# Modulated retention and differential attention block with product-key expert retrieval

A Trainium2 kernel in raw Bass, and a series of changes to it. Each change is traced through the code, then its result is given.

The kernel normalises and modulates 512 tokens, mixes them through eight retention and eight differential attention heads, and then routes each token to experts by product keys. One SBUF tensor, arena, holds most large buffers as views, and other tensors are placed by address over parts of it and reused from phase to phase. In the expert layer the first token tile gathers expert rows by indirect DMA, while the other three tiles stream all expert rows in 128 blocks through two-slot rings, with operands split into high and low parts for TensorE. The sync engine issues the streaming loads and stores, ScalarE makes the high parts and evacuates PSUM, VectorE makes the low parts and weights, and GpSimd issues the gathers. Named semaphores order the engines and the DMAs against each other; several, such as w_rdy and g_out, receive a head start from VectorE before the dense phase begins.

## The inputs

The reference program's inputs, by name, type and shape:

~~~text
x_prompt: float32 [1, 256, 2048]
x_sample: float32 [1, 256, 2048]
c_prompt: float32 [1, 2048]
c_sample: float32 [1, 2048]
ada_w: float32 [1, 2048, 12288]
ada_b: float32 [1, 12288]
mix_pre_w: float32 [1, 2048]
mix_post_w: float32 [1, 2048]
ffn_pre_w: float32 [1, 2048]
ffn_post_w: float32 [1, 2048]
w_in: float32 [1, 2048, 7168]
w_out: float32 [1, 2048, 2048]
ret_decay_fwd: float32 [1, 8]
ret_decay_bwd: float32 [1, 8]
ret_gn_w: float32 [1, 1024]
diff_lambda_q1: float32 [1, 64]
diff_lambda_k1: float32 [1, 64]
diff_lambda_q2: float32 [1, 64]
diff_lambda_k2: float32 [1, 64]
diff_subln_w: float32 [1, 128]
peer_w_query: float32 [1, 2048, 2048]
peer_sub_keys: float32 [1, 8, 2, 128, 128]
peer_u: float32 [1, 16384, 2048]
peer_v: float32 [1, 16384, 2048]
~~~

## The kernel

This version passes the check below. Parts that the changes do not touch are left out, as marked.

~~~python
import math
import numpy as np
P = 128
D = 2048
KD = D // P
SEQ = 256
GROUPS = 2
TPG = SEQ // P
NT = GROUPS * TPG
T = NT * P
HEADS = 8
DQK = 64
MODS = 6
NB = 512
ADA_BLOCKS = MODS * D // NB
EPS = 1e-6
LAM_INIT = 0.8 - 0.6 * math.exp(-0.3 * 0)
PEER_HEADS = 8
NKEYS = 128
TOPK = 16
SLOTS = PEER_HEADS * TOPK
WOC = 256
RSQRT_MAGIC = 0x5F3759DF
LOWEST = -3.0e38
GATHERED = 1
DT = NT - GATHERED
ND = DT * P
RING = 4
HALF = D // 2
PAIRS = NKEYS // 2
def build_program(nc, x, ct, ada_w, ada_b, rows, w_t, w_v, w_o, w_q, keys_t, decay, lams, post1, pre2, post2,
                  u_t, u_tab, v_tab, ident_c, dist_c, alibi_c, iota_c, out, mod_d, g_d, w_d):
    import concourse.bass as bass
    from concourse import mybir
    from contextlib import ExitStack
    f32, i32, u32, f32r = mybir.dt.float32, mybir.dt.int32, mybir.dt.uint32, mybir.dt.float32r
    ALU, ACT, AX = mybir.AluOpType, mybir.ActivationFunctionType, mybir.AxisListType.X
    ds = bass.ds
    with ExitStack() as ctx:
        def sbuf(name, shape, dtype=f32):
            return ctx.enter_context(nc.sbuf_tensor("sb_" + name, shape, dtype))
        def semaphore(name):
            return ctx.enter_context(nc.semaphore(name))
        base = (nc.sbuf_base + 31) // 32 * 32
        sizes = [NT * D, NT * D, NT * D, 14336]
        arena = sbuf("arena", [P, sum(sizes)])
        X0, H0, M0, W0 = (sum(sizes[:n]) for n in range(4))
        big_x, big_h, big_m, big_w = (arena[:, a:a + n] for a, n in zip((X0, H0, M0, W0), sizes))
        small = sbuf("small", [P, 11264])
        def placed(name, at, shape, dtype=f32):
            return nc.alloc_sbuf_tensor_at("sb_" + name, shape, dtype, offset=base + 4 * at)
        def rounded(name, at, shape):
            return placed(name, at, shape, f32r)
        ident = sbuf("ident", [P, P])
        cols = sbuf("cols", [P, 96])
        tiny = sbuf("tiny", [P, 512])
        x_sb = big_x[:, :].rearrange("p (t d) -> p t d", t=NT)
        h_t = big_h[:, :].rearrange("p (k t) -> p k t", k=KD)
        o_sb = big_h[:, :].rearrange("p (t d) -> p t d", t=NT)
        mix_t = big_m[:, :].rearrange("p (k t) -> p k t", k=KD)
        slab_t = big_w[:, 0:8192].rearrange("p (k c) -> p k c", k=KD)
        slab_v = big_w[:, 8192:14336].rearrange("p (k c) -> p k c", k=KD)
        def carver(arena):
            at = [0]
            def take(n):
                at[0] += n
                assert at[0] <= arena.shape[1], at[0]
                return arena[:, at[0] - n:at[0]]
            return take
        take = carver(small)
        k_t, q_t, dk_t, dq_t = (take(T) for _ in range(4))
        vd = take(NT * 2 * P).rearrange("p (t m c) -> p t m c", t=NT, m=2)
        e_g = take(NT * P).rearrange("p (t c) -> p t c", t=NT)
        gate = take(NT * P).rearrange("p (t c) -> p t c", t=NT)
        dist = take(2 * 384).rearrange("p (s u) -> p s u", s=2)
        decay_log = take(384)
        decay_tab = take(384)
        ret_p = take(GROUPS * 512).rearrange("p (g s t) -> p g s t", g=GROUPS, s=TPG)
        soft = take(4 * 512).rearrange("p (u m k) -> p u m k", u=4, m=2)
        attn = take(4 * SEQ).rearrange("p (u k) -> p u k", u=4)
        attn_t = take(4 * SEQ).rearrange("p (u s q) -> p u s q", u=4, s=TPG)
        alibi = take(2 * SEQ).rearrange("p (t k) -> p t k", t=TPG)
        take = carver(small)
        keys_sb = take(2 * PEER_HEADS * NKEYS)
        qt_sb = take(2 * T).rearrange("p (m t) -> p m t", m=2)
        masked = take(NT * 256).rearrange("p (t j) -> p t j", t=NT)
        cand = take(NT * 256).rearrange("p (t j) -> p t j", t=NT)
        onehot = take(NT * 256)
        slot_keys = take(2 * NT * SLOTS).rearrange("p (m t s) -> p m t s", m=2, t=NT)
        eidx = small[:, 8192:8704].bitcast(u32).rearrange("p (t s) -> p t s", t=NT)
        gates = small[:, 8704:9216].rearrange("p (t s) -> p t s", t=NT)
        mod_rows = small[0:GROUPS, 0:3 * NB].rearrange("g (r n) -> g r n", r=3)
        cols_in = small[:, 6 * NB + 256:6 * NB + 384]
        lam_in = small[:, 6 * NB:6 * NB + 4 * DQK].rearrange("p (v d) -> p v d", v=4)
        bias_rows = small[0:GROUPS, 3 * NB:6 * NB].rearrange("g (r n) -> g r n", r=3)
        ada_ring = [big_w[:, 0:8192], big_m[:, :], big_h[:, :]]
        ada_ring = [a.rearrange("p (k n) -> p k n", k=KD) for a in ada_ring]
        wo_ring = [big_w[:, i * KD * WOC:(i + 1) * KD * WOC].rearrange("p (k n) -> p k n", k=KD) for i in range(2)]
        post1_sb, pre2_sb = (big_w[:, i * D:(i + 1) * D] for i in (0, 1))
        gate1_sb, scale2_sb, shift2_sb = (big_w[:, i * D:(i + 1) * D] for i in (4, 5, 6))
        wq_ring = [big_w[:, 4096:8192], big_w[:, 8192:12288]]
        wq_ring = [w.rearrange("p (k n) -> p k n", k=KD) for w in wq_ring]
        h2_t = placed("h2_t", M0, [P, KD, T])
        gather_ring = small[:, 0:RING * D].rearrange("p (r d) -> p r d", r=RING)
        by_slot = small[:, 0:3 * ND].rearrange("p (v n) -> p v n", v=3)
        hot = small[:, 9216:11264].rearrange("p (r v x k) -> p r v x k", r=2, v=2, x=4)
        table_sb = arena[:, H0 + D:H0 + D + NKEYS * P].rearrange("p (i n) -> p i n", i=NKEYS)
        at = H0 + D
        raw_ring = placed("raw_ring", at, [P, 2, D])
        at += 2 * D
        g_ring = arena[:, at:at + 2 * ND].rearrange("p (r n) -> p r n", r=2)
        gelu_sb = arena[:, at + 2 * ND:at + 4 * ND].rearrange("p (r n) -> p r n", r=2)
        w_ring = arena[:, at + 4 * ND:at + 6 * ND].rearrange("p (r n) -> p r n", r=2)
        at += 6 * ND
        raw_hi = rounded("raw_hi", at, [P, 2, D])
        raw_lo = rounded("raw_lo", at + 2 * D, [P, 2, D])
        at = W0 + D
        h2_hi = rounded("h2_hi", at, [P, KD, ND])
        h2_lo = rounded("h2_lo", at + KD * ND, [P, KD, ND])
        wraw_ring = placed("wraw_ring", at, [P, 2, 2, ND])
        w_hi = rounded("w_hi", at + 4 * ND, [P, 2, 2, ND])
        w_lo = rounded("w_lo", at + 8 * ND, [P, 2, 2, ND])
        y_dense = arena[:, at + 12 * ND:at + 12 * ND + DT * D].rearrange("p (t d) -> p t d", t=DT)
        acc = big_h[:, 0:D]
        gate2_sb, post2_sb, out_sb, out2_sb = (small[:, i * D:(i + 1) * D] for i in range(4))
        take = carver(tiny)
        ss_x = take(8)
        rstd_x = take(8)
        nt_a, nt_b, nt_y = take(8), take(8), take(8)
        silu_c = take(2 * KD)
        silu_e = take(2 * KD)
        lg_all = take(2 * HEADS)
        lg_t = [take(2 * HEADS) for _ in range(3)]
        lg_h = take(2)
        lam_dot = take(4)
        lam = take(2)
        bn6 = take(NT * 6).rearrange("p (t s) -> p t s", t=NT)
        mv = take(NT * 2).rearrange("p (t s) -> p t s", t=NT)
        nmax = take(4 * 2).rearrange("p (u m) -> p u m", u=4)
        esum = take(4 * 2).rearrange("p (u m) -> p u m", u=4)
        coef = take(4 * 2).rearrange("p (u m) -> p u m", u=4)
        iota = sbuf("iota", [P, NKEYS])
        iota16 = iota[:, 0:TOPK]
        stage = [take(RING).bitcast(u32) for _ in range(2)]
        hid = take(RING)
        ss_out = take(4)
        dif_ss = take(4)
        sub_w = take(1)
        hid_all = take(SLOTS)
        take = carver(sbuf("ret_out", [P, 8 * P]))
        ret_o = take(NT * P).rearrange("p (t c) -> p t c", t=NT)
        diff_o = take(NT * P).rearrange("p (t c) -> p t c", t=NT)
        take = carver(sbuf("tops", [P, 960]))
        top_v = take(2 * NT * TOPK).rearrange("p (m t k) -> p m t k", m=2, t=NT)
        top_i = take(2 * NT * TOPK).bitcast(u32).rearrange("p (m t k) -> p m t k", m=2, t=NT)
# ... lines 156 to 163 left out
        psum = ctx.enter_context(nc.psum_tensor("ps_all", [P, 8 * NB], f32))
        def bank(i):
            return psum[:, i * NB:(i + 1) * NB]
        names = """consts rows_in x_in cols_in sumsq silu_e silu colsT cols_ev a1_cols lg_e lam_e lg_rdy
# ... lines 168 to 171 left out
            wq_in0 wq_in1 key_in q_mm q_ev sc_mm sc_dve gl_in gl_exp eidx_rdy
            h2_hi h2_lo g_fin bs_t bs_ev g_hot g_mm g_ev g_out ru_in0 ru_in1 rg_in0 rg_in1 raw_hi raw_lo up_mm gelu w_rdy w_out0 w_out1
            h2_ps stage gr_in0 gr_in1 gr_in2 gr_in3 gr_used hid_rdy hid_gelu slot_w
            rv_in0 rv_in1 rw_in0 rw_in1 whi wlo down_mm down_ev acc_sq y y_out fin_in
            dve act spare""".split()
        S = {n: semaphore("s_" + n) for n in names}
        block = ctx.enter_context(nc.Block())
        def wait(eng, name, value):
            if not isinstance(value, int) or value > 0:
                eng.wait_ge(S[name], value)
        def wait_alone(eng, name, value):
            wait(eng, name, value)
            eng.sem_inc(S["spare"], 1)
        PRE1, GN, SUB = 4 * KD, 5 * KD, 5 * KD + HEADS
        MOD_ROWS = 2 * 2 * KD
        def groups_of(unit):
            return unit // TPG, unit % TPG
        @block.sync
        def _(sp):
# ... lines 191 to 196 left out
            def ada_load(n, r):
                sp.dma_start(ada_ring[r], ada_w[ds(n, 1)].rearrange("a p k n -> p (a k) n")).then_inc(S[f"ada_in{r}"], 16)
                sp.dma_start(bias_rows[:, r, :], ada_b[:, ds(n * NB, NB)].partition_broadcast(GROUPS)).then_inc(S[f"ada_in{r}"], 16)
            def mod_store(n, r):
                sp.wait_ge(S["ada_row"], n + 1)
                sp.dma_start(mod_d[:, ds(n * NB, NB)], mod_rows[:, r, :]).then_inc(S[f"mod_out{r}"], 16)
# ... lines 203 to 234 left out
            sp.wait_ge(S["dif_sd"], 4 * (HEADS - 1))
            sp.dma_start(alibi, alibi_c[HEADS - 1]).then_inc(S["alibi_in"], 16)
            def wo_load(n, r):
                sp.dma_start(wo_ring[r], w_o[ds(n, 1)].rearrange("a p k n -> p (a k) n")).then_inc(S[f"wo_in{r}"], 16)
            sp.wait_ge(S["proj"], 8 * HEADS)
            for r in range(2):
                wo_load(r, r)
            def coef_load(g):
                for dst, v in ((gate1_sb, 2), (shift2_sb, 3), (scale2_sb, 4)):
                    sp.dma_start(dst, mod_d[g:g + 1, v * D:(v + 1) * D].partition_broadcast(P)).then_inc(S["coef_in"], 16)
            coef_load(0)
            with sp.Fori(1, D // WOC // 2) as i:
                for r in range(2):
                    sp.wait_ge(S["wo_mm"], (i * 2 + r - 1) * NT)
                    wo_load(i * 2 + r, r)
            sp.wait_ge(S["wo_mm"], D // WOC * NT)
            sp.dma_start(post1_sb, post1.partition_broadcast(P)).then_inc(S["coef_in"], 16)
            sp.dma_start(pre2_sb, pre2.partition_broadcast(P)).then_inc(S["coef_in"], 16)
            sp.dma_start(wq_ring[0], w_q[0]).then_inc(S["wq_in0"], 16)
            sp.dma_start(keys_sb, keys_t).then_inc(S["key_in"], 16)
            sp.wait_ge(S["grp_done"], 1)
            coef_load(1)
            sp.wait_ge(S["grp_done"], 2)
            sp.dma_start(wq_ring[1], w_q[1]).then_inc(S["wq_in1"], 16)
            with sp.Fori(1, PEER_HEADS // 2) as i:
                for r in range(2):
                    sp.wait_ge(S["q_mm"], 2 * (i * 2 + r - 1))
                    sp.dma_start(wq_ring[r], w_q[ds(i * 2 + r, 1)].rearrange("a p k n -> p (a k) n")).then_inc(S[f"wq_in{r}"], 16)
            for t in range(DT):
                sp.wait_ge(S["g_ev"], 32 * (t + 1) + 4)
                sp.dma_start(g_d[:, :, t * P:(t + 1) * P].rearrange("i j n -> j i n"), table_sb).then_inc(S["g_out"], 16)
            sp.wait_ge(S["g_out"], 16 * DT + 1)
            def up_loads(n, r):
                wait(sp, "raw_lo", n - 1)
                sp.dma_start(raw_ring[:, r, :], u_t[ds(n, 1)].rearrange("a p d -> p (a d)")).then_inc(S[f"ru_in{r}"], 16)
                wait(sp, "w_rdy", n + 1)
                sp.dma_start(g_ring[:, r, :], g_d[ds(n, 1)].rearrange("a p n -> p (a n)")).then_inc(S[f"rg_in{r}"], 16)
            def up_store(n, r):
                sp.wait_ge(S["w_rdy"], n + 3)
                sp.dma_start(w_d[ds(n, 1)].rearrange("a p n -> p (a n)"), w_ring[:, r, :]).then_inc(S[f"w_out{r}"], 16)
            for r in range(2):
                up_loads(r, r)
            with sp.Fori(1, NKEYS // 2) as i:
                for r in range(2):
                    up_loads(2 * i + r, r)
                    up_store(2 * i + r - 2, r)
            for r in range(2):
                up_store(NKEYS - 2 + r, r)
            for r in range(2):
                sp.wait_ge(S[f"w_out{r}"], 16 * NKEYS // 2)
            def down_loads(half, m, r, n):
                wait(sp, "raw_lo", NKEYS + n - 1)
                v = v_tab[ds(m * 2 * P, 2 * P), ds(half * HALF, HALF)].rearrange("(e p) d -> p e d", e=2)
                sp.dma_start(raw_ring[:, r, :].rearrange("p (e d) -> p e d", e=2), v).then_inc(S[f"rv_in{r}"], 16)
                wait(sp, "wlo", n - 1)
                sp.dma_start(wraw_ring[:, r, :, :], w_d[ds(2 * m, 2)].rearrange("e p n -> p e n")).then_inc(S[f"rw_in{r}"], 16)
            sp.wait_ge(S["up_mm"], NKEYS)
            for r in range(2):
                down_loads(0, r, r, r)
            with sp.Fori(1, PAIRS // 2) as i:
                for r in range(2):
                    down_loads(0, 2 * i + r, r, 2 * i + r)
            with sp.Fori(0, PAIRS // 2) as i:
                for r in range(2):
                    down_loads(1, 2 * i + r, r, PAIRS + 2 * i + r)
            sp.wait_ge(S["gr_used"], 2 * SLOTS + RING)
            sp.dma_start(post2_sb, post2.partition_broadcast(P)).then_inc(S["fin_in"], 16)
            for t in range(NT):
                g = t // TPG
                if t % TPG == 0:
# ... lines 305 to 310 left out
        def _(pe):
            mm = nc.tensor.matmul
            def ada_block(i, r):
                n = i * 3 + r
                wait(pe, f"ada_in{r}", 32 * (i + 1))
                wait(pe, "ada_row", n - 2)
                for k in range(KD):
                    last = mm(bank(r)[0:GROUPS, :], silu_c[:, k * GROUPS:(k + 1) * GROUPS], ada_ring[r][:, k, :],
                              start=k == 0, stop=k == KD - 1)
                last.then_inc(S["ada_mm"], 1)
# ... lines 321 to 331 left out
            for k in range(KD):
                if k >= 4:
                    wait(pe, "xtr_dve" if k % 2 else "xtr_act", (k - 4) // 2 + 1)
                for t in range(NT):
                    last = nc.tensor.transpose(bank(4 + k % 4)[:, t * P:(t + 1) * P],
                                               big_m[:, t * D + k * P:t * D + (k + 1) * P], ident[:, :])
                last.then_inc(S["xtr"], 1)
            def project(h, n):
# ... lines 340 to 354 left out
            def ret_scores(a, g):
                wait(pe, "proj_ev", 8 * a + 2)
                wait(pe, "out_te", 2 * (a - 1) + g + 1)
                for s in range(TPG):
                    last = mm(bank(4 + g)[:, s * SEQ:(s + 1) * SEQ], k_t[:, (g * TPG + s) * P:(g * TPG + s + 1) * P],
                              q_t[:, g * SEQ:(g + 1) * SEQ], start=True, stop=True)
                last.then_inc(S["ret_s"], 1)
# ... lines 362 to 413 left out
                def p(n):
                    if h is not None:
                        project(h, n)
                def step(f, *units):
                    if a is not None:
                        for u in units:
                            f(a, u)
# ... lines 421 to 444 left out
            def wo_block(i, r):
                wait(pe, f"wo_in{r}", 16 * (i + 1))
                wait(pe, "wo_dve" if r else "wo_act", NT * i)
                for t in range(NT):
                    for k in range(KD):
                        last = mm(bank(4 * r + t)[:, 0:WOC], mix_t[:, k, t * P:(t + 1) * P], wo_ring[r][:, k, :],
                                  start=k == 0, stop=k == KD - 1)
                    last.then_inc(S["wo_mm"], 1)
# ... lines 453 to 467 left out
            def route_head(i, r):
                hd = i * 2 + r
                wait(pe, f"wq_in{r}", 16 * (i + 1))
                for m in range(2):
                    wait(pe, "q_ev", 2 * (hd - 1) + m + 1)
                    for k in range(KD):
                        last = mm(bank(m), wq_ring[r][:, k, m * P:(m + 1) * P], h2_t[:, k, :], start=k == 0, stop=k == KD - 1)
                    last.then_inc(S["q_mm"], 1)
                for m in range(2):
# ... lines 477 to 490 left out
            for v, src in enumerate((slot_keys[:, 0], slot_keys[:, 1], gates)):
                for t in range(DT):
                    last = nc.tensor.transpose(bank(4 + v)[:, t * P:(t + 1) * P], src[:, GATHERED + t, :], ident[:, :])
            last.then_inc(S["bs_t"], 1)
            pe.wait_ge(S["bs_ev"], 1)
            with pe.Fori(0, DT * P // 16) as i:
                for s in range(4):
                    n = i * 4 + s
                    wait(pe, "g_hot", n + 1)
                    wait(pe, "g_ev", n + 1)
                    for x in range(4):
                        last = mm(bank(4 + s)[:, x * P:(x + 1) * P], hot[:, s % 2, 1, x, :], hot[:, s % 2, 0, x, :],
                                  start=True, stop=True)
                    last.then_inc(S["g_mm"], 1)
            def split_products(b, parts, start, stop):
                (a_hi, a_lo), (b_hi, b_lo) = parts
                mm(b, a_hi, b_hi, start=start, stop=False)
                mm(b, a_hi, b_lo, start=False, stop=False)
                return mm(b, a_lo, b_hi, start=False, stop=stop)
            pe.wait_ge(S["h2_lo"], 1)
            with pe.Fori(0, NKEYS // 2) as i:
                for r in range(2):
                    n = 2 * i + r
                    wait(pe, "raw_lo", n + 1)
                    wait(pe, "gelu", n + 1)
                    for k in range(KD):
                        e = slice(k * P, (k + 1) * P)
                        last = split_products(bank(4 + r)[:, 0:ND], ((raw_hi[:, r, e], raw_lo[:, r, e]), (h2_hi[:, k, :], h2_lo[:, k, :])),
                                              k == 0, k == KD - 1)
                    last.then_inc(S["up_mm"], 1)
            def down_pair(n, r, first, final):
                wait(pe, "raw_lo", NKEYS + n + 1)
                wait(pe, "wlo", n + 1)
                for e in range(2):
                    start, stop = first and e == 0, final and e == 1
                    for t in range(DT):
                        toks = slice(t * P, (t + 1) * P)
                        hi, lo = w_hi[:, r, e, toks], w_lo[:, r, e, toks]
# ... lines 529 to 534 left out
            for half in range(2):
                if half:
                    pe.wait_ge(S["down_ev"], 2 * DT)
                for r in range(2):
                    down_pair(half * PAIRS + r, r, r == 0, False)
# ... lines 540 to 545 left out
        def _(act):
# ... lines 547 to 567 left out
            def decay_exp(a):
                act.wait_ge(S["dlog"], a + 1)
                wait(act, "ret_pd", 2 * a)
                acti(decay_tab, decay_log, ACT.Exp).then_inc(S["dtab"], 1)
# ... lines 572 to 586 left out
            def soft_exp(a, u):
                wait(act, "dif_m", 4 * a + u // TPG * TPG + 2)
                for m in range(2):
                    last = acti(soft[:, u, m, :], soft[:, u, m, :], ACT.Exp, scale=DQK ** -0.5, bias=nmax[:, u, m:m + 1],
                                accum_out=esum[:, u, m:m + 1])
                last.then_inc(S["dif_e"], 1)
            def attn_evacuate(a, u):
                wait(act, "dif_t", 4 * a + u + 1)
                wait(act, "dif_v", 4 * (a - 1) + u + 1)
                acti(attn_t[:, u, :, :], bank(4 + u % 2)[:, 0:SEQ].rearrange("p (s q) -> p s q", s=TPG), ACT.Copy)\
                    .then_inc(S["dif_te"], 1)
            def dif_square(a, u):
                wait(act, "dif_v", 4 * a + u + 1)
                acti(soft[:, u, 0, 0:P], bank(6 + u % 2)[:, 0:P], ACT.Square, accum_out=dif_ss[:, u:u + 1])\
                    .then_inc(S["dif_sq"], 1)
            def out_evacuate(a, w):
                wait_alone(act, "out_t", 2 * a + w + 1)
                scale = sub_w if w else cols[:, ds(GN + a, 1)]
                acti(mix_t[:, ds(a + w * HEADS, 1), :].rearrange("p a t -> p (a t)"), bank(4 + w), ACT.Copy, scale=scale)\
                    .then_inc(S["out_te"], 1)
            def head_step(h, a):
                def p(*ns):
                    if h is not None:
                        for n in ns:
                            evacuate(h, n)
                def step(f, *units):
                    if a is not None:
                        for u in units:
                            f(a, u)
# ... lines 616 to 635 left out
            def wo_evacuate(i):
                for t in range(NT):
                    wait_alone(act, "wo_mm", (2 * i) * NT + t + 1)
                    acti(o_sb[:, t, ds(2 * i * WOC, WOC)], bank(t)[:, 0:WOC], ACT.Copy).then_inc(S["wo_act"], 1)
# ... lines 640 to 647 left out
            def h2_evacuate(t):
                for kk in range(4):
                    act.wait_ge(S["h2tr"], 4 * t + kk + 1)
                    acti(h2_t[:, 4 * kk:4 * kk + 4, t * P:(t + 1) * P], bank(kk).rearrange("p (j c) -> p j c", j=4), ACT.Copy)\
                        .then_inc(S["h2tr_ev"], 1)
            act.wait_ge(S["o_sq"], NT)
# ... lines 654 to 660 left out
            def query_evacuate(i):
                for r in range(2):
                    for m in range(2):
                        hd = i * 2 + r
                        wait(act, "q_mm", 2 * hd + m + 1)
                        wait(act, "sc_mm", 2 * (hd - 1) + m + 1)
                        acti(qt_sb[:, m, :], bank(m), ACT.Copy).then_inc(S["q_ev"], 1)
            query_evacuate(0)
            with act.Fori(1, PEER_HEADS // 2) as i:
                query_evacuate(i)
            act.wait_ge(S["gl_in"], 1)
            acti(gates, gates, ACT.Exp).then_inc(S["gl_exp"], 1)
            act.wait_ge(S["q_mm"], 2 * PEER_HEADS)
            acti(h2_hi[:, :, :], h2_t[:, :, GATHERED * P:T], ACT.Copy).then_inc(S["h2_hi"], 1)
            act.wait_ge(S["sc_dve"], 2 * PEER_HEADS)
            acti(psum[:, 0:D], o_sb[:, 0, :], ACT.Copy).then_inc(S["h2_ps"], 1)
            act.wait_ge(S["bs_t"], 1)
            acti(by_slot, psum[:, 4 * NB:7 * NB].rearrange("p (v n) -> p v n", v=3)[:, :, 0:ND], ACT.Copy).then_inc(S["bs_ev"], 1)
            act.wait_ge(S["h2_lo"], 1)
            with act.Fori(0, DT) as t:
                with act.Fori(0, P // 16) as q:
                    for s in range(4):
                        n = t * 32 + q * 4 + s
                        if s == 0:
                            wait_alone(act, "g_out", 16 * t + 1)
                        wait_alone(act, "g_mm", n + 3)
                        acti(table_sb[:, :, ds(q * 16 + s * 4, 4)], bank(4 + s).rearrange("p (x i) -> p i x", x=4), ACT.Copy)\
                            .then_inc(S["g_ev"], 1)
            def high_part(n, r, sem, count):
                wait(act, f"{sem}_in{r}", count)
                return acti(raw_hi[:, r, :], raw_ring[:, r, :], ACT.Copy)
            def up_gelu(n, r):
                wait(act, "up_mm", n + 1)
                wait(act, "w_rdy", n + 1)
                acti(gelu_sb[:, r, :], bank(4 + r)[:, 0:ND], ACT.Gelu).then_inc(S["gelu"], 1)
            for r in range(2):
                high_part(r, r, "ru", 16).then_inc(S["raw_hi"], 1)
            with act.Fori(1, NKEYS // 2) as i:
                for r in range(2):
                    n = 2 * i + r
                    wait(act, "up_mm", n - 1)
                    high_part(n, r, "ru", 16 * (i + 1)).then_inc(S["raw_hi"], 1)
                    up_gelu(n - 2, r)
            for r in range(2):
                up_gelu(NKEYS - 2 + r, r)
            act.wait_ge(S["hid_rdy"], SLOTS // RING + 1)
            acti(hid_all, hid_all, ACT.Gelu).then_inc(S["hid_gelu"], 1)
            def down_parts(n, r, uses):
                wait(act, "down_mm", n - 1)
                high_part(n, r, "rv", 16 * (uses + 1)).then_inc(S["raw_hi"], 1)
                wait(act, f"rw_in{r}", 16 * (uses + 1))
                acti(w_hi[:, r, :, :], wraw_ring[:, r, :, :], ACT.Copy).then_inc(S["whi"], 1)
            def down_evacuate(half):
                act.wait_ge(S["down_mm"], (half + 1) * PAIRS)
                for t in range(DT):
                    last = acti(y_dense[:, t, half * HALF:(half + 1) * HALF], psum[:, 2 * t * NB:2 * (t + 1) * NB], ACT.Copy)
                    last.then_inc(S["down_ev"], 2)
            for r in range(2):
                down_parts(r, r, 0)
            with act.Fori(1, PAIRS // 2) as i:
                for r in range(2):
                    down_parts(2 * i + r, r, i)
            for r in range(2):
                down_parts(PAIRS + r, r, PAIRS // 2)
            down_evacuate(0)
# ... lines 726 to 728 left out
            down_evacuate(1)
            act.wait_ge(S["down_ev"], 4 * DT)
            act.wait_ge(S["gr_used"], 2 * SLOTS + RING)
            for t in range(NT):
                wait(act, "acc_sq", t)
                acti(junk, acc if t == 0 else y_dense[:, t - 1, :], ACT.Square, accum_out=ss_out[:, t:t + 1]).then_inc(S["acc_sq"], 1)
        @block.vector
        def _(dve):
            vec = nc.vector
            chain = [0]
            def link(ins):
                chain[0] += 1
                ins.then_inc(S["dve"], 1)
                dve.wait_ge(S["dve"], chain[0])
            class Chain:
                def __init__(self, before, turn, per_turn):
                    self.base, self.n, self.per_turn = turn * per_turn + before, 0, per_turn
                def __call__(self, ins, alone=False):
                    self.n += 1
                    ins.then_inc(S["dve"], 1)
                    (wait_alone if alone else wait)(dve, "dve", self.base + self.n)
                def done(self):
                    assert self.n == self.per_turn, self.n
            def rsqrt(link, out_, v, y, a):
                link(vec.tensor_scalar(a.bitcast(i32), v.bitcast(i32), 1, None, ALU.logical_shift_right))
                link(vec.tensor_scalar(y.bitcast(i32), a.bitcast(i32), -1.0, float(RSQRT_MAGIC), ALU.mult, ALU.add))
                for n in range(4):
                    link(vec.scalar_tensor_tensor(a, y, -0.5, y, ALU.mult, ALU.mult))
                    link(vec.tensor_tensor(a, a, v, ALU.mult))
                    link(vec.scalar_tensor_tensor(out_ if n == 3 else y, a, 1.5, y, ALU.add, ALU.mult))
            RSQRT = 14
# ... lines 760 to 783 left out
            dve.wait_ge(S["lam_e"], 2)
            link(vec.tensor_tensor(lam[:, 0:1], lam_dot[:, 1:2], lam_dot[:, 0:1], ALU.subtract))
            vec.tensor_scalar(lam[:, 0:1], lam[:, 0:1], -LAM_INIT, None, ALU.add).then_inc(S["lg_rdy"], 1)
            dve.wait_ge(S["sumsq"], NT)
            link(vec.tensor_scalar(nt_a[:, 0:NT], ss_x[:, 0:NT], 1.0 / D, EPS, ALU.mult, ALU.add))
            rsqrt(link, rstd_x[:, 0:NT], nt_a[:, 0:NT], nt_y[:, 0:NT], nt_b[:, 0:NT])
            def ada_row(i, r):
                wait(dve, "ada_mm", i * 3 + r + 1)
                wait(dve, f"mod_out{r}", 16 * i)
                vec.tensor_tensor(mod_rows[:, r, :], bank(r)[0:GROUPS, :], bias_rows[:, r, :], ALU.add).then_inc(S["ada_row"], 1)
# ... lines 794 to 798 left out
            for t in range(NT):
                vec.tensor_scalar(big_m[:, t * D:(t + 1) * D], x_sb[:, t, :], rstd_x[:, t:t + 1], None, ALU.mult).then_inc(S["xs"], 1)
            dve.wait_ge(S["cols_ev"], 1)
            link(vec.tensor_scalar(sub_w, cols[:, SUB:SUB + 1], 1.0 - LAM_INIT, None, ALU.mult))
# ... lines 803 to 814 left out
            def decay_logs(a, link):
                wait(dve, "dtab", a)
                dve.sem_inc(S["spare"], 1)
                link(vec.tensor_copy(lg_h, lg_all[:, ds(2 * a, 2)]))
                link(vec.tensor_scalar(decay_log, dist[:, 1, :], lg_h[:, 1:2], None, ALU.mult))
                vec.scalar_tensor_tensor(decay_log, dist[:, 0, :], lg_h[:, 0:1], decay_log, ALU.mult, ALU.add).then_inc(S["dlog"], 1)
            def ret_decay(a, g, link):
                wait(dve, "ret_s", 2 * a + g + 1)
                wait(dve, "dtab", a + 1)
                wait(dve, "ret_v", 2 * (a - 1) + g + 1)
                for s in range(TPG):
                    last = vec.tensor_tensor(ret_p[:, g, s, :], bank(4 + g)[:, s * SEQ:(s + 1) * SEQ],
                                             decay_tab[:, P * (1 - s):P * (1 - s) + SEQ], ALU.mult)
                last.then_inc(S["ret_pd"], 1)
# ... lines 829 to 847 left out
            def ret_norm(a, g, link):
# ... lines 849 to 858 left out
                for tt in range(TPG):
                    t = g * TPG + tt
                    last = vec.tensor_scalar(ret_o[:, t, :], bank(6 + g)[:, tt * P:(tt + 1) * P], mv[:, t, 0:1],
                                             nt_y[:, 4 + tt:5 + tt], ALU.subtract, ALU.mult)
                link(last)
                vec.tensor_tensor(ret_o[:, g * TPG:(g + 1) * TPG, :], ret_o[:, g * TPG:(g + 1) * TPG, :],
# ... lines 865 to 873 left out
            def silu_gate(h, t, link):
                wait(dve, "proj_ev", 8 * h + 5 + t)
                link(vec.tensor_scalar(e_g[:, t, :], e_g[:, t, :], 1.0, None, ALU.add))
                link(vec.reciprocal(e_g[:, t, :], e_g[:, t, :]))
                vec.tensor_tensor(gate[:, t, :], e_g[:, t, :], bank(t)[:, P:2 * P], ALU.mult).then_inc(S["gate"], 1)
            def head_step(h, a, link):
                def step(f, *units):
                    if a is not None:
                        for u in units:
                            f(a, u, link)
                def gates_of(*tiles):
                    if h is not None:
                        for t in tiles:
                            silu_gate(h, t, link)
# ... lines 888 to 898 left out
            def plain(ins, alone=False):
                link(ins)
# ... lines 901 to 903 left out
            PER_HEAD = 4 + 8 + 2 * (3 + RSQRT + 1) + 2 * (1 + RSQRT) + 8 + 2
# ... lines 905 to 949 left out
            def route_head(i, r, link):
# ... lines 951 to 963 left out
                for m in range(2):
                    op, by = (ALU.bitwise_and, TOPK - 1) if m else (ALU.logical_shift_right, 4)
                    link(vec.tensor_scalar(part_u, best_p.rearrange("p t k -> p (t k)"), by, None, op))
                    link(vec.tensor_copy(part_f, part_u))
                    link(vec.tensor_tensor(hot, part_f.rearrange("p (t k) -> p t k", t=NT).unsqueeze(3).to_broadcast(pairs),
                                           iota16.unsqueeze(1).unsqueeze(1).to_broadcast(pairs), ALU.is_equal))
                    link(vec.tensor_tensor(hot, hot, top_if[:, m].unsqueeze(2).to_broadcast(pairs), ALU.mult))
                    link(vec.tensor_reduce(pick[:, m], hot, axis=AX, op=ALU.add))
                link(vec.scalar_tensor_tensor(pair_id.rearrange("p t k -> p (t k)"), pick[:, 0].rearrange("p t k -> p (t k)"),
                                              float(NKEYS), pick[:, 1].rearrange("p t k -> p (t k)"), ALU.mult, ALU.add), alone=True)
                for m in range(2):
                    vec.tensor_copy(slot_keys[:, m, :, ds(hd * TOPK, TOPK)], pick[:, m])
                vec.tensor_copy(eidx[:, :, ds(hd * TOPK, TOPK)], pair_id)
                link(vec.tensor_tensor(gates[:, :, ds(hd * TOPK, TOPK)], best_v, best_v[:, :, 0:1].to_broadcast([P, NT, TOPK]),
                                       ALU.subtract))
            PER_ROUTE = 3 * 3 + 4 + 10 + 1 + 0
            with dve.Fori(0, PEER_HEADS // 2) as i:
                c = Chain(chain[0], i, 2 * PER_ROUTE)
                for r in range(2):
                    route_head(i, r, c)
                c.done()
            chain[0] += PEER_HEADS * PER_ROUTE
            dve.sem_inc(S["gl_in"], 1)
            dve.wait_ge(S["gl_exp"], 1)
            by_head = gates.rearrange("p t (h k) -> p (t h) k", k=TOPK)
            sums = soft_e[:, 0:NT * PEER_HEADS]
            link(vec.tensor_reduce(sums, by_head, axis=AX, op=ALU.add))
            link(vec.reciprocal(sums, sums))
            link(vec.tensor_tensor(by_head, by_head, sums.unsqueeze(2).to_broadcast([P, NT * PEER_HEADS, TOPK]), ALU.mult))
            dve.sem_inc(S["g_fin"], 1)
            dve.wait_ge(S["h2_hi"], 1)
            vec.tensor_tensor(h2_lo[:, :, :], h2_t[:, :, GATHERED * P:T], h2_hi[:, :, :].bitcast(f32), ALU.subtract).then_inc(S["h2_lo"], 1)
            for name, n in (("g_ev", 4), ("g_mm", 2), ("g_out", 1), ("gelu", 2), ("gr_used", RING), ("hid_rdy", 1), ("w_rdy", 2)):
                dve.sem_inc(S[name], n)
            dve.wait_ge(S["bs_ev"], 1)
            with dve.Fori(0, DT * P // 16) as i:
                for s in range(4):
                    wait_alone(dve, "g_mm", i * 4 + s + 1)
                    for x in range(4):
                        tok = [by_slot[:, v, ds(i * 16 + s * 4 + x, 1)] for v in range(3)]
                        vec.tensor_scalar(hot[:, s % 2, 0, x, :], iota[:, :], tok[0], None, ALU.is_equal)
                        last = vec.tensor_scalar(hot[:, s % 2, 1, x, :], iota[:, :], tok[1], tok[2], ALU.is_equal, ALU.mult)
                    last.then_inc(S["g_hot"], 1)
            def low_part(n, r):
                wait(dve, "raw_hi", n + 1)
                vec.tensor_tensor(raw_lo[:, r, :], raw_ring[:, r, :], raw_hi[:, r, :].bitcast(f32), ALU.subtract).then_inc(S["raw_lo"], 1)
            def up_weights(n, r, uses):
                wait(dve, "gelu", n + 3)
                wait(dve, f"rg_in{r}", 16 * (uses + 1))
                wait(dve, f"w_out{r}", 16 * uses)
                vec.tensor_tensor(w_ring[:, r, :], gelu_sb[:, r, :], g_ring[:, r, :], ALU.mult).then_inc(S["w_rdy"], 1)
            def dot(i, j):
                if j == 0:
                    wait_alone(dve, "hid_rdy", i + 1)
                wait(dve, f"gr_in{j}", 16 * (i + 1))
                vec.tensor_tensor_reduce(out=gather_ring[:, j, :], in0=gather_ring[:, j, :], in1=psum[:, 0:D], scale=1.0, scalar=0.0,
                                         op0=ALU.mult, op1=ALU.add, accum_out=hid[:, j:j + 1]).then_inc(S["gr_used"], 1)
            def dots_done(i):
                wait_alone(dve, "gr_used", (i + 2) * RING)
                vec.tensor_copy(hid_all[:, ds(i * RING, RING)], hid).then_inc(S["hid_rdy"], 1)
            dve.wait_ge(S["h2_ps"], 1)
            for r in range(2):
                low_part(r, r)
            for j in range(2):
                dot(0, j)
            for j in range(2, RING):
                low_part(j, j % 2)
                dot(0, j)
                up_weights(j - 2, j % 2, 0)
            dots_done(0)
            with dve.Fori(1, SLOTS // RING) as i:
                for j in range(RING):
                    n = i * RING + j
                    wait(dve, "up_mm", n - 1)
                    low_part(n, j % 2)
# ... lines 1039 to 1046 left out
            def down_low(n, r):
                wait(dve, "down_mm", n - 1)
                low_part(NKEYS + n, r)
                wait(dve, "whi", n + 1)
                vec.tensor_tensor(w_lo[:, r, :, :], wraw_ring[:, r, :, :], w_hi[:, r, :, :].bitcast(f32), ALU.subtract).then_inc(S["wlo"], 1)
            def accumulate(i, j):
                wait(dve, f"gr_in{j}", 16 * (SLOTS // RING + i + 1))
                wait_alone(dve, "gr_used", SLOTS + RING + i * RING + j)
                vec.scalar_tensor_tensor(acc, gather_ring[:, j, :], hid_all[:, ds(i * RING + j, 1)], acc, ALU.mult, ALU.add)\
                    .then_inc(S["gr_used"], 1)
            for j in range(RING):
                down_low(j, j % 2)
                accumulate(0, j)
            with dve.Fori(1, SLOTS // RING) as i:
                for j in range(RING):
                    down_low(i * RING + j, j % 2)
                    accumulate(i, j)
            dve.wait_ge(S["acc_sq"], NT)
# ... lines 1065 to 1076 left out
        def _(pool):
            def gathers(table, before, i, parity):
                nc.gpsimd.tensor_copy(stage[parity], eidx[:, 0, ds(i * RING, RING)]).then_inc(S["stage"], 1)
                wait_alone(pool, "stage", before + i + 1)
                for j in range(RING):
                    wait_alone(pool, "gr_used", (before + i) * RING + j + 1)
                    pool.indirect_dma_start(out=gather_ring[:, j, :], out_offset=None, in_=table,
                                            in_offset=bass.IndirectOffsetOnAxis(ap=stage[parity][:, j:j + 1], axis=0))\
                        .then_inc(S[f"gr_in{j}"], 16)
            pool.wait_ge(S["g_hot"], DT * P // 4)
            for before, table in ((0, u_tab), (SLOTS // RING, v_tab)):
                with pool.Fori(0, SLOTS // RING // 2) as i:
                    for parity in range(2):
                        gathers(table, before, 2 * i + parity, parity)
_INS = ["x", "ct", "ada_w", "ada_b", "rows", "w_t", "w_v", "w_o", "w_q", "keys_t", "decay", "lams", "post1", "pre2", "post2",
        "u_t", "u_tab", "v_tab", "ident", "dist", "alibi", "iota"]
def constants():
# ... lines 1094 to 1100 left out
    return {"ident": np.eye(P, dtype=np.float32), "dist": dist, "alibi": alibi,
            "iota": np.tile(np.arange(NKEYS, dtype=np.float32), (P, 1))}
# ... lines 1103 to 1105 left out
    def heads(*mats):
        return np.stack(mats, 3).transpose(2, 1, 0, 3, 4).reshape(HEADS, P, KD, len(mats) * P)
    def blocks(w, n):
        return w.reshape(KD, P, w.shape[1] // n, n).transpose(2, 1, 0, 3)
# ... lines 1110 to 1127 left out
def kernel(**inputs):
# ... lines 1129 to 1134 left out
    for name in _INS:
        a = np.ascontiguousarray(laid[name])
        arrays[f"in_{name}"] = a
        args.append(nc.dram_tensor(f"in_{name}", a.shape, mybir.dt.from_np(a.dtype), kind="ExternalInput").ap())
    out = nc.dram_tensor("out_0", (T, D), mybir.dt.float32, kind="ExternalOutput").ap()
    mod_d = nc.dram_tensor("mod_scratch", (GROUPS, MODS * D), mybir.dt.float32).ap()
    g_d = nc.dram_tensor("table_scratch", (NKEYS, P, ND), mybir.dt.float32).ap()
    w_d = nc.dram_tensor("weights_scratch", (NKEYS, P, ND), mybir.dt.float32).ap()
# ... lines 1143 to 1146 left out
~~~

## The check

Each version is built for the chip and then run in the instruction-level simulator with its race detector on. The run must end, and the outputs must be finite and agree with the reference within bounds. A version can fail by a data race (a PSUM bank conflict among them), a semaphore race, a deadlock, NaN or inf, wrong values, a read of memory that it has not written, or a refusal by the build. The simulator fills memory that was never written with NaN and refuses most reads of bytes that still belong to an earlier tile.

## Change 1, to the kernel above

~~~diff
--- before.py
+++ after.py
@@ -106,7 +106,7 @@
         hot = small[:, 9216:11264].rearrange("p (r v x k) -> p r v x k", r=2, v=2, x=4)
         table_sb = arena[:, H0 + D:H0 + D + NKEYS * P].rearrange("p (i n) -> p i n", i=NKEYS)
         at = H0 + D
-        raw_ring = placed("raw_ring", at, [P, 2, D])
+        raw_ring = arena[:, at:at + 2 * D].rearrange("p (r d) -> p r d", r=2)
         at += 2 * D
         g_ring = arena[:, at:at + 2 * ND].rearrange("p (r n) -> p r n", r=2)
         gelu_sb = arena[:, at + 2 * ND:at + 4 * ND].rearrange("p (r n) -> p r n", r=2)
@@ -117,7 +117,7 @@
         at = W0 + D
         h2_hi = rounded("h2_hi", at, [P, KD, ND])
         h2_lo = rounded("h2_lo", at + KD * ND, [P, KD, ND])
-        wraw_ring = placed("wraw_ring", at, [P, 2, 2, ND])
+        wraw_ring = arena[:, at:at + 4 * ND].rearrange("p (r e n) -> p r e n", r=2, e=2)
         w_hi = rounded("w_hi", at + 4 * ND, [P, 2, 2, ND])
         w_lo = rounded("w_lo", at + 8 * ND, [P, 2, 2, ND])
         y_dense = arena[:, at + 12 * ND:at + 12 * ND + DT * D].rearrange("p (t d) -> p t d", t=DT)
~~~

The change makes raw_ring and wraw_ring views of arena at the same offsets, where each was a tensor placed over arena under its own name. Two things are to be checked: whether the subtract in low_part may read an arena view while raw_hi and raw_lo are tensors placed inside arena's range, and whether the same holds for wraw_ring, w_hi and w_lo in down_low.

`up_loads` fills `raw_ring` by DMA, `high_part` copies it into `raw_hi`, and `low_part` subtracts `raw_hi` from it into `raw_lo`. The view covers words 10240 to 14336 of each partition, `raw_hi` 16640 to 20736 and `raw_lo` 20736 to 24832, so they share no byte. The load writes the view's bytes as arena and both readers read them as arena, while `raw_hi` is written and read under its own name. `low_part` waits for `raw_hi` at n + 1, and a half is reloaded only at `raw_lo` n - 1, after the subtract two blocks back.

`wraw_ring` covers 26624 to 28160, `w_hi` runs on to 29696 and `w_lo` to 31232, all over the old `h2_hi`. `sp.wait_ge(S["up_mm"], NKEYS)` holds the loads until 128 up products have read `h2_hi`, and the load then makes its bytes arena's. ScalarE waits for `rw_in{r}` before raising `whi`, `down_low` waits for `whi` at n + 1, and the reload waits for `wlo` at n - 1. Each read matches its writer in name and order.

Verdict: it passes the check.

Result: the version passed the check.

## Change 2, to the kernel above

~~~diff
--- before.py
+++ after.py
@@ -263,7 +263,7 @@
             for t in range(DT):
                 sp.wait_ge(S["g_ev"], 32 * (t + 1) + 4)
                 sp.dma_start(g_d[:, :, t * P:(t + 1) * P].rearrange("i j n -> j i n"), table_sb).then_inc(S["g_out"], 16)
-            sp.wait_ge(S["g_out"], 16 * DT + 1)
+            sp.wait_ge(S["g_out"], 16 * DT)
             def up_loads(n, r):
                 wait(sp, "raw_lo", n - 1)
                 sp.dma_start(raw_ring[:, r, :], u_t[ds(n, 1)].rearrange("a p d -> p (a d)")).then_inc(S[f"ru_in{r}"], 16)
~~~

The change lowers the sync engine's wait on g_out, ahead of the up_loads calls, from 16 * DT + 1 to 16 * DT. Two things are to be checked: whether g_out, with the vector engine's own increment counted, reaches 16 * DT only when every store to g_d has fully landed, and whether the first raw_ring load starts only after the last store has read table_sb.

`g_out` receives 1 from VectorE's `("g_out", 1)` and 16 from each of DT = 3 stores, 49 in all. Before filling `table_sb` for t = 2, ScalarE waits for `16 * t + 1` = 33, so the first two stores are complete. The third is issued at `g_ev` = 32 * 3 + 4 = 100, with `g_out` standing at exactly 33. The lowered wait asks for 48, which is 33 + 15.

The Trainium skill's page "DMA: Bandwidth & Descriptors" states that up to 16 engines each add 1 as their own share lands, and that only the full 16 means all data has landed. The wait can therefore pass with one engine's share of the third store still outstanding: a race on the semaphore.

The next step is `up_loads(0, 0)`, whose `raw_lo` threshold is -1, so `wait` emits nothing. Its load fills words 10240 to 12288, the first words of `table_sb`. The `g_ring` load behind it reads `g_d` before its last columns are sure to be there.

Verdict: it fails with a semaphore race.

Result: the version failed with a semaphore race.

~~~text
SemaphoreRace: SP (I-284) waits for semaphore $180 s_g_out >= 48, which can be met part-way through SP (I-282) (incremented it to 49): on hardware the wait may pass before all of it has landed.
~~~

## Change 3, to the kernel above

~~~diff
--- before.py
+++ after.py
@@ -100,7 +100,7 @@
         gate1_sb, scale2_sb, shift2_sb = (big_w[:, i * D:(i + 1) * D] for i in (4, 5, 6))
         wq_ring = [big_w[:, 4096:8192], big_w[:, 8192:12288]]
         wq_ring = [w.rearrange("p (k n) -> p k n", k=KD) for w in wq_ring]
-        h2_t = placed("h2_t", M0, [P, KD, T])
+        h2_t = mix_t
         gather_ring = small[:, 0:RING * D].rearrange("p (r d) -> p r d", r=RING)
         by_slot = small[:, 0:3 * ND].rearrange("p (v n) -> p v n", v=3)
         hot = small[:, 9216:11264].rearrange("p (r v x k) -> p r v x k", r=2, v=2, x=4)
~~~

The change makes h2_t the arena view mix_t, where it was a separate tensor placed at M0 over the same bytes. Two things are to be checked: whether the subtract into h2_lo may read an arena view while h2_lo and h2_hi are tensors placed inside arena's range, and whether the matmuls in route_head read through h2_t exactly what h2_evacuate wrote there.

`h2_evacuate` writes `h2_t` as `mix_t`, words 16384 to 24576 of arena. `h2_hi` covers 26624 to 32768 and `h2_lo` 32768 to 38912, so the placed tensors share no byte with the view. The subtract reads the view under arena, the tensor that wrote it, and reads `h2_hi` under the name ScalarE's copy wrote. `dve.wait_ge(S["h2_hi"], 1)` puts it behind that copy. Both sources belong to the tensor they are read through.

`mix_t` is `big_m` cut as `"p (k t) -> p k t"` with k = 16, so element (k, t) lies at M0 + 512 * k + t, where a placed [P, KD, T] tensor has it. `h2_evacuate` covers k in four groups of four and tokens in four tiles of 128, which is every element `mm(bank(m), wq_ring[r][:, k, m * P:(m + 1) * P], h2_t[:, k, :]` reads.

The next writer of these words is the `table_sb` copy. It waits for `h2_lo`, which follows `h2_hi`, which follows `act.wait_ge(S["q_mm"], 2 * PEER_HEADS)`, so all sixteen query products have read first. The bytes and waits are unchanged.

Verdict: it passes the check.

Result: the version passed the check.

## Change 4, to the kernel above

~~~diff
--- before.py
+++ after.py
@@ -267,10 +267,10 @@
             def up_loads(n, r):
                 wait(sp, "raw_lo", n - 1)
                 sp.dma_start(raw_ring[:, r, :], u_t[ds(n, 1)].rearrange("a p d -> p (a d)")).then_inc(S[f"ru_in{r}"], 16)
-                wait(sp, "w_rdy", n + 1)
+                wait(sp, "w_rdy", n - 1)
                 sp.dma_start(g_ring[:, r, :], g_d[ds(n, 1)].rearrange("a p n -> p (a n)")).then_inc(S[f"rg_in{r}"], 16)
             def up_store(n, r):
-                sp.wait_ge(S["w_rdy"], n + 3)
+                sp.wait_ge(S["w_rdy"], n + 1)
                 sp.dma_start(w_d[ds(n, 1)].rearrange("a p n -> p (a n)"), w_ring[:, r, :]).then_inc(S[f"w_out{r}"], 16)
             for r in range(2):
                 up_loads(r, r)
~~~

The change lowers the w_rdy thresholds by two in up_loads and up_store, and leaves the vector engine's initial increment of w_rdy as it was. Two things are to be checked: whether the g_ring load for n starts only after up_weights for n - 2 has read that half, and whether up_store for n reads w_ring only after up_weights for n has written it.

`w_rdy` starts at 2 from VectorE and gains 1 per `up_weights`, so `up_weights` for n - 2 has run once the count is n + 1. The lowered wait asks for n - 1. At n = 2 that is 1, which the head start alone meets. The other wait ahead of this load is `raw_lo` at 1, which follows `low_part(0, 0)` and so only `ru_in0`; it says nothing of `rg_in0`. The load for n = 2 thus goes into `g_ring[:, 0, :]` with neither the landing of load 0 nor its reader `up_weights(0, 0, 0)` behind it.

The two writes hit the same 384 words. The Trainium skill's DMA page says a later DMA on a queue may finish its write before an earlier one, so sharing the SP queue does not order these two writes. This is a data race between the two loads.

`up_store` carries a second fault: for n = 0 it asks for 1, also met by the head start, so it may read `w_ring[:, 0, :]` before its product is written. In the loop `up_loads(2 * i + r, r)` precedes `up_store(2 * i + r - 2, r)`, so the load is met first.

Verdict: it fails with a data race.

Result: the version failed with a data race.

~~~text
RaceCondition: Single-core race (core 0)
WRITE(sb_arena) without proper synchronization with prior op WRITE(sb_arena) that updates s_rg_in0 to 16, but this WRITE only waited on s_rg_in0 >= 0. Both are SDMA packets (numbered per (queue, engine) ring, over the whole run, in the order their producers registered them): prior is packets on HWDGE queue of SP (qSPDynamicHW) engines 0,1,2,3,4,5,6,7,8,9,10,11,12,13,14,15 (#138 on engine 0); current is packets on HWDGE queue of SP (qSPDynamicHW) engines 0,1,2,3,4,5,6,7,8,9,10,11,12,13,14,15 (#142 on engine 0): same ring (engine 0), but no packet from #138 up to (not including) #142 carries DMB [cut]
[cut]
~~~

## Change 5, to the kernel above

~~~diff
--- before.py
+++ after.py
@@ -691,7 +691,7 @@
                 return acti(raw_hi[:, r, :], raw_ring[:, r, :], ACT.Copy)
             def up_gelu(n, r):
                 wait(act, "up_mm", n + 1)
-                wait(act, "w_rdy", n + 1)
+                wait(act, "w_rdy", n - 1)
                 acti(gelu_sb[:, r, :], bank(4 + r)[:, 0:ND], ACT.Gelu).then_inc(S["gelu"], 1)
             for r in range(2):
                 high_part(r, r, "ru", 16).then_inc(S["raw_hi"], 1)
@@ -993,7 +993,7 @@
             dve.sem_inc(S["g_fin"], 1)
             dve.wait_ge(S["h2_hi"], 1)
             vec.tensor_tensor(h2_lo[:, :, :], h2_t[:, :, GATHERED * P:T], h2_hi[:, :, :].bitcast(f32), ALU.subtract).then_inc(S["h2_lo"], 1)
-            for name, n in (("g_ev", 4), ("g_mm", 2), ("g_out", 1), ("gelu", 2), ("gr_used", RING), ("hid_rdy", 1), ("w_rdy", 2)):
+            for name, n in (("g_ev", 4), ("g_mm", 2), ("g_out", 1), ("gelu", 2), ("gr_used", RING), ("hid_rdy", 1)):
                 dve.sem_inc(S[name], n)
             dve.wait_ge(S["bs_ev"], 1)
             with dve.Fori(0, DT * P // 16) as i:
~~~

The change removes the vector engine's initial increment of w_rdy by two and lowers the w_rdy threshold in up_gelu by two. Two things are to be checked: whether up_gelu for n overwrites gelu_sb only after up_weights for n - 2 has read that half, and whether the w_rdy thresholds in up_loads and up_store can be reached by the up_weights calls that do not depend on them.

Without the head start `w_rdy` counts finished `up_weights` calls only. `up_gelu` for n needs calls 0 to n - 2, which is n - 1 of them, and its threshold is now n - 1. At n = 2 it waits for 1, the call that read half 0, so the `gelu_sb` place holds.

`up_loads` still asks for n + 1. For n = 0 the sync engine issues the first `raw_ring` load and then stops at `wait(sp, "w_rdy", n + 1)` with `w_rdy` 0 against 1. That count must come from `up_weights(0, 0, 0)`, which VectorE issues after `low_part(0, 0)` and `low_part(1, 1)`. The first runs, since `high_part` for block 0 has raised `raw_hi` to 1; the second needs 2. ScalarE's second `high_part` waits for `ru_in1` at 16 and sees 0, because that load is in `up_loads(1, 1)`, behind the sync engine's stop. Sync waits for VectorE, VectorE for ScalarE, ScalarE for sync.

`up_store` has the same fault, asking for 3 at n = 0 where its own product brings 1, but the sync engine stops before reaching it.

Verdict: it deadlocks.

Result: the version deadlocked.

~~~text
DeadlockException: Deadlock detected!
simulate(): machine quiescent with 7 timeline(s) still parked — deadlock:
  Core 0: SP waits for DVE, DVE waits for ACT, ACT waits for SP.
  The program has branches, so an instruction said to be still to come may never run.
  Core 0: SP is stuck at I-286 (DMACopy, kernel.py:271): s_w_rdy (Sem189) is 0 and must be >= 1. DVE I-5561 (TensorTensor, kernel.py:1014) would add 1, but comes 10 instructions after I-5548, where DVE is stuck; 7 more instructions would add to it.
  Core 0: DVE is stuck at I-5548 (TensorTensor, kernel.py:1009): s_raw_hi (Sem185) is 1 and must be >= 2. ACT I-3247 (Activation, kernel.py:691) would add 1, but ACT is stuck at it; 10 more instructions would add to it.
[cut]
~~~
